# A change to a kernel

A Trainium2 kernel in raw Bass. Each change is traced through the code before it is run; then its result is given, and at the end why.

## The inputs

From the reference program:

~~~python
D_MODEL = 1024
BATCH = 1
SEQ = 2048
DEPTH = 1
DEC_BATCH = 8
DEC_SEQ = 1
PAST_LEN = 16384
PAGE_SIZE = 128
D_A = D_MODEL // 2
D_B = D_MODEL // 2
D_MIX = D_A + D_B
N_POOL = 4
POOL_WINDOWS = (2, 4, 8, 16)
POOL_GC = D_A // N_POOL
POOL_BUF = max(POOL_WINDOWS) - 1
HEAD_DIM = 128
N_HEADS_B = D_B // HEAD_DIM
D_QKV = 3 * D_B
CONV_K = 4
GDN_CHUNK = 64
D_IN = 2 * D_A + D_QKV + D_B + 2 * N_HEADS_B
EPS = 1e-6
kernel_name = 'hybrid_pool_gdn_decoder_step'
_drawn_inputs = setup_inputs
def setup_inputs(seed: int = 0) -> dict:
    key = jax.random.key(seed)
    ks = jax.random.split(key, 20)
    def nrm(k, shape, s):
        return jax.random.normal(k, shape, jnp.float32) * s
    dt = jnp.exp(jax.random.uniform(ks[16], (DEPTH, N_HEADS_B), jnp.float32, math.log(1e-3), math.log(1e-1)))
    return {
        'x_prompt': nrm(ks[0], (BATCH, SEQ, D_MODEL), 1.0),
        'x_sample': nrm(ks[1], (DEC_BATCH, DEC_SEQ, D_MODEL), 1.0),
        'c_prompt': nrm(ks[2], (BATCH, D_MODEL), 1.0),
        'c_sample': nrm(ks[3], (DEC_BATCH, D_MODEL), 1.0),
        'state_pool': nrm(ks[4], (DEPTH, DEC_BATCH, POOL_BUF, D_A), 1.0),
        'state_conv': nrm(ks[5], (DEPTH, DEC_BATCH, CONV_K - 1, D_QKV), 1.0),
        'state_ssm': nrm(ks[6], (DEPTH, DEC_BATCH, N_HEADS_B, HEAD_DIM, HEAD_DIM), 0.05),
        'w_ada': nrm(ks[7], (DEPTH, D_MODEL, 3 * D_MODEL), 0.1 * D_MODEL ** -0.5),
        'b_ada': nrm(ks[8], (DEPTH, 3 * D_MODEL), 0.01),
        'pre_norm_w': 1.0 + nrm(ks[9], (DEPTH, D_MODEL), 0.05),
        'post_norm_w': 1.0 + nrm(ks[10], (DEPTH, D_MODEL), 0.05),
        'w_in': nrm(ks[11], (DEPTH, D_MODEL, D_IN), D_MODEL ** -0.5),
        'conv_w': nrm(ks[12], (DEPTH, CONV_K, D_QKV), CONV_K ** -0.5),
        'pool_w': nrm(ks[13], (DEPTH, N_POOL, POOL_GC, POOL_GC), POOL_GC ** -0.5),
        'pool_scale': 1.0 + nrm(ks[14], (DEPTH, D_A), 0.05),
        'a_log': jnp.log(jax.random.uniform(ks[15], (DEPTH, N_HEADS_B), jnp.float32, 1.0, 16.0)),
        'dt_bias': dt + jnp.log(-jnp.expm1(-dt)),
        'o_norm_w': 1.0 + nrm(ks[17], (DEPTH, HEAD_DIM), 0.05),
        'w_out': nrm(ks[18], (DEPTH, D_MIX, D_MODEL), D_MIX ** -0.5),
    }
def setup_inputs(seed=0):
    import zlib
    import numpy as np
    out = dict(_drawn_inputs(seed))
    spreads = {}
    factors = {'post_norm_w': 8.0, 'pool_scale': 8.0, 'o_norm_w': 8.0}
    for name, (base, spread) in spreads.items():
        noise = np.random.default_rng([zlib.crc32(name.encode()), seed]).standard_normal(out[name].shape)
        drawn = base * np.exp(spread * noise) if base else spread * noise
        out[name] = __import__('jax').numpy.asarray(drawn.astype(out[name].dtype))
    for name, factor in factors.items():
        out[name] = (out[name] * factor).astype(out[name].dtype)
    return out
~~~

## The kernel

This version passes the check below. Parts that the changes do not touch are left out, as marked.

~~~python
from contextlib import ExitStack
import concourse.bass as bass
from concourse import mybir
F32 = mybir.dt.float32
F32R = mybir.dt.float32r
BF16 = mybir.dt.bfloat16
ALU = mybir.AluOpType
ACT = mybir.ActivationFunctionType
AX = mybir.AxisListType
P = 128
DM = 1024
KT = DM // P
SEQ = 2048
BT = 512
NB = SEQ // BT
C = 128
NC = BT // C
H = 4
NQ = 12
# ... lines 20 to 22 left out
NS = 8
NW = 32
OUT = 24
EPS = 1e-6
BS = 32
NBK = P // BS
LEVELS = (32, 64)
NL = len(LEVELS)
# ... lines 31 to 33 left out
PARTS = 8 * (OUT - NQ)
HEAD = 28
# ... lines 36 to 42 stand in the diff
WS = 3
# ... lines 44 to 57 left out
    def __init__(self, sem, per, step=1, credit=None, at=0, turns=1):
        self.sem, self.per, self.step = sem, per, step
        self.credit = per if credit is None else credit
        self.at, self.turns = at, turns
# ... lines 62 to 67 left out
    for sc, q, at in ((r - 1, 0, 0), (r - 2, 3, 3), (r - 1, 1, 2), (r - 1, 2, 4)):
# ... lines 69 to 75 left out
        sc, q = scan_step(r, p)
# ... lines 77 to 89 left out
def pool_after(n):
    if n >= PARTS or n % 8 != 7:
# ... lines 92 to 100 stand in the diff
def absent(kind, it):
    return (kind in FIRST_JOBS and it != 0) or (kind == "xf" if it == NB - 1 else kind in SAMPLE_JOBS)
def psum_jobs(it):
    jobs = []
# ... lines 105 to 121 left out
    for slot, (c, p, sc, q, parts) in enumerate(PLAN):
# ... lines 123 to 141 left out
        if sc is not None:
            jobs += {0: [("ks", sc), ("qs", sc)], 1: [("u", sc)], 2: [("mv", sc), ("su", sc)],
                     3: [("ot", sc)]}[q]
            if sc == NC - 1 and q == 2:
                jobs += [("out", 0), ("out", 1)]
# ... lines 147 to 154 stand in the diff
            jobs.append(("so", 1))
# ... lines 156 to 160 left out
    jobs = [(kind, n) for kind, n in jobs if not absent(kind, it)]
# ... lines 162 to 172 left out
    return jobs, banks
# ... lines 174 to 181 stand in the diff
    out = []
    for slot, (c, p, sc, q, parts) in enumerate(PLAN):
        for n in parts:
            out += {0: ["pg2"], 32: ["pg3"], 64: ["pg4a", "pg4"]}.get(n, [])
        for name, at in SAMPLE_SLOT.items():
# ... lines 187 to 191 left out
    for slot, (c, p, sc, q, parts) in enumerate(PLAN):
        for n in parts:
            out += [f"pj{NQ + n // 8}"] if n < PARTS and n % 8 == 0 else []
        for name, job in (("conv", "silu"), ("gate", "z_tanh")):
# ... lines 196 to 203 left out
    return out
# ... lines 205 to 211 stand in the diff
    ctx = ExitStack()
    with ctx:
        def sb(name, shape, dt=F32):
            return ctx.enter_context(nc.sbuf_tensor(name, shape, dt))
        def over(name, base, offset, shape, dt=F32):
            return nc.alloc_sbuf_tensor_at(name, shape, dt, offset=base + offset)
# ... lines 218 to 220 left out
        def event(name, per, step=1, credit=None):
            return Event(ctx.enter_context(nc.semaphore(name)), per, step, credit)
        def chain(name, per, *steps):
            shared = ctx.enter_context(nc.semaphore(name))
            return [Event(shared, per, at=i, turns=len(steps)) for i in range(len(steps))]
        def sem(name):
            return ctx.enter_context(nc.semaphore(name))
        KB = 1024
# ... lines 229 to 246 left out
        hhi = over("hhi", rd, 0, [P, KT, BT], F32R)
        hlo = over("hlo", rd, 16 * KB, [P, KT, BT], F32R)
        re_ = region("region_e", 40 * KB)
        rf = region("region_f", 4 * KB)
        htmp = over("htmp", rf, 0, [P, 2, BT])
# ... lines 252 to 258 stand in the diff
        spt = over("spt", rw, 0, [2 * NS, WR, BT])
        xb = over("xb", re_, 24 * KB, [P, 4, DM])
        tmpa = sb("tmpa", [P, 2, BT])
        raw = sb("raw", [P, RAW, BT + CK - 1])
        ru = region("region_u", 4224)
# ... lines 264 to 269 stand in the diff
        rp = region("region_p", 4 * KB)
        pooled = over("pooled", rp, 0, [P, 2, BT])
# ... lines 272 to 281 left out
        pair = sb("pair", [2 * NS, NS])
# ... lines 283 to 285 left out
        ident = sb("ident", [P, P])
        upper = sb("upper", [P, P])
        ones = sb("ones", [P, P])
        dmask = sb("dmask", [P, P])
        lmask = sb("lmask", [P, NL, P])
# ... lines 291 to 298 stand in the diff
        ftab = sb("ftab", [P, NG, 16])
# ... lines 300 to 306 left out
        rows9 = [t[0:1 + NS, j] for t in (tmpa, pooled) for j in range(2)]
        ssx = sb("ssx", [P, 4]); rx0 = sb("rx0", [P, 4]); rx = sb("rx", [P, 4])
# ... lines 309 to 315 stand in the diff
        ssb = sb("ssb", [P, 8, NC])
        kk1 = sb("kk1", [P, NC, H]); kk2 = sb("kk2", [P, NC, H]); bb = sb("bb", [P, NC, H]); bke = sb("bke", [P, NC, H])
# ... lines 318 to 324 stand in the diff
        pbuf = over("pbuf", rf, 1152, [P, PB, NG, NS])
        pj = over("pj", rf, 3072, [P, 24, NS])
        gvb = over("gvb", rf, 3840, [P, NS, 2, H])
# ... lines 328 to 330 left out
        kq = over("kq", rg, 1536, [P, NS, H, 2])
        zs, ym = over("zs", rg, 1792, [P, 8, NS]), over("ym", rg, 2048, [P, 8, NS])
        pls = over("pls", rg, 2304, [P, NG, NS])
# ... lines 334 to 339 stand in the diff
        kept = nc.dram_tensor("kept_w", (NW, P, 2 * DM), F32, kind="Internal").ap()
# ... lines 341 to 345 left out
        def spread(e, c):
# ... lines 347 to 353 left out
        PREW, PSC, ONW, NEA, DTB = 0, 8, 12, 13, 17
        acc = [ctx.enter_context(nc.psum_tensor(f"acc{i}", [P, BT], F32)) for i in range(2)]
        ring = [ctx.enter_context(nc.psum_tensor(f"ring{i}", [P, BT], F32)) for i in range(BANKS)]
        def bank(kind, n=0):
            return ring[JOB_BANK[now[0]][JOB_AT[now[0]][kind, n]]]
# ... lines 359 to 363 left out
        def heads(t):
            return t[:, :].rearrange("p (h c) -> p h c", h=H)
        def bc(col, n=C):
# ... lines 367 to 392 left out
        raw_f, hist_in, hist_out = event("raw_f", NQ), event("hist_in", NQ), event("hist_out", NQ)
# ... lines 394 to 401 stand in the diff
        tanh_f, z_f = event("tanh_f", 8), event("z_f", 8)
        u_f, u_in, u_out, u_add, win_f = (event("u_f", 4), event("u_in", 4), event("u_out", 4),
                                          event("u_add", 10), event("win_f", 4))
        pooled_f, ya_f = event("pooled_f", 4), event("ya_f", 4)
        kt_f, d_e = (event(n, NC) for n in ("kt_f", "d_e"))
        rv_f, d_1, d_2, d_b, lt_f, mt_f, y_0, x_0 = (
            event(n, NC) for n in ("rv_f", "d_1", "d_2", "d_b", "lt_f", "mt_f", "y_0", "x_0"))
        sub_f = event("sub_f", SUBS)
        ld_f, lb_f, yx_f = event("ld_f", NBK), event("lb_f", 1), event("yx_f", 2)
# ... lines 411 to 424 left out
        job = {kind: event("job_" + kind, per_job.get(kind, NC)) for kind in dict.fromkeys(k for jobs in JOBS for k, _ in jobs)
               if kind not in FIRST_JOBS}
# ... lines 427 to 430 left out
        s_const, s_prm, s_prm2, s_prm3, s_pre = (sem(n) for n in ("s_const", "s_prm", "s_prm2", "s_prm3", "s_pre"))
        s_cact, s_mod, s_modc, s_rows, s_tr, s_trc, s_row, s_rowc = (sem(n) for n in (
            "s_cact", "s_mod", "s_modc", "s_rows", "s_tr", "s_trc", "s_row", "s_rowc"))
        s_cin, s_ident, s_half, s_htmp, s_gate, gate_out = (sem(n) for n in (
# ... lines 435 to 438 left out
        pool_held, pe_held = sem("pool_held"), sem("pe_held")
# ... lines 440 to 442 left out
        def done(who, step):
            return sample_sem[who], SAMPLE_STEPS[who].index(step) + 1
        def step(who, name):
            assert SAMPLE_STEPS[who][taken[who]] == name, (who, name, SAMPLE_STEPS[who][taken[who]])
            taken[who] += 1
# ... lines 448 to 454 stand in the diff
        def bank_free(eng, it, kind, n=0, *needs):
            assert now[0] == max(it, 0)
            before, late, of = JOB_AT[now[0]][kind, n], False, now[0]
            while True:
                before -= 1
                if before < 0:
                    late, of = True, max(it - 1, 0)
                    before = len(JOBS[of]) - 1
                if JOB_BANK[of][before] == JOB_BANK[now[0]][JOB_AT[now[0]][kind, n]]:
                    break
            needs = list(needs)
            pk, pn = JOBS[of][before]
            if pk == "out":
                pn = 4 * (pn // 2) + 2 + pn % 2
            if pk in SAMPLE_JOBS:
                eng.wait_ge(*sample_reader[pk](pn))
            elif pk in FIRST_JOBS:
                eng.wait_ge(*first_reader[pk](pn))
            elif not (late and it is PROLOGUE):
                needs += [(ev, pn - ev.per if late else pn) for ev in reader[pk]]
            latest = {}
            for ev, m in needs:
                if ev.sem not in latest or ev.rank(m) > latest[ev.sem][0]:
                    latest[ev.sem] = ev.rank(m), ev, m
            for _, ev, m in latest.values():
                eng.wait_ge(*ev(it, m))
        PROLOGUE, LAST = -1, NB - 1
# ... lines 482 to 494 left out
        def _(sp):
# ... lines 496 to 537 left out
                    sp.dma_start(a["y"][it, t], ytok[:, t]).then_inc(y_out.sem, 16)
# ... lines 539 to 544 stand in the diff
                             (vec[:, NEA:NEA + 4], a["a_log"].to_broadcast([P, H])),
                             (vec[:, DTB:DTB + 4], a["dt_bias"].to_broadcast([P, H])),
# ... lines 547 to 652 left out
        def _(act):
# ... lines 654 to 689 left out
            def tile(it, t):
                act.wait_ge(*proj(it, t))
                if t < NQ:
                    act.wait_ge(*conv(it, t - RAW))
                    act.wait_ge(*hist_out(it, t - RAW))
                    nc.scalar.activation(raw[:, t % RAW, CK - 1:], acc[t % 2][:], ACT.Copy).then_inc(raw_f.sem, 1)
                else:
                    kind, n = tile_kind(t)
                    if kind == "z":
                        if n == 0:
                            act.wait_ge(*job["ss"](it, 7))
                            act.wait_ge(*job["ss"](it, 6))
                        act.wait_ge(*z_f(it, n - 2))
                        nc.scalar.activation(tmpa[:, n % 2], acc[t % 2][:], ACT.Tanh, scale=0.5).then_inc(tanh_f.sem, 1)
# ... lines 704 to 709 stand in the diff
            def split_cols(cols):
                nc.scalar.activation(yhi[:, 4:8, cols], y32[:, 4:8, cols], ACT.Copy).then_inc(yhi_f.sem, 1)
            def split_y(it, m):
                act.wait_ge(*ya_f(it, m))
# ... lines 714 to 867 left out
        def front_xn(dve, it, tiles=range(4)):
# ... lines 869 to 871 left out
        def front_lo(dve, it, m):
            dve.wait_ge(*h_hi(it, m))
            nc.vector.tensor_tensor(hlo[:, m], htmp[:, m % 2], hhi[:, m].bitcast(F32), ALU.subtract).then_inc(h_lo.sem, 1)
# ... lines 875 to 881 stand in the diff
            nc.vector.memset(st[:], 0.0)
# ... lines 883 to 892 left out
            for hf in range(2):
# ... lines 894 to 896 left out
                for e in range(2):
                    dve.wait_ge(s_tr, 2 * hf + 2)
                    of = slice(8 * e + 4 * hf, 8 * e + 4 * hf + 4)
                    col = 36 * e
# ... lines 901 to 911 left out
                        row_copy(2)
# ... lines 913 to 921 stand in the diff
            dve.wait_ge(*done("pe", "hs"))
# ... lines 923 to 925 left out
            nc.vector.tensor_tensor(hs[:], hs[:], mod[:, 0:8, 1:1 + NS], ALU.add).then_inc(*step("dve", "h"))
            dve.wait_ge(*done("dve", "h"))
# ... lines 928 to 936 stand in the diff
                dve.wait_ge(s_prm3, 32)
                nc.vector.tensor_tensor(grow[:, cols], grow[:, cols], bank("ada", m)[0:1 + NS, :], ALU.add).then_inc(s_trc, 1)
# ... lines 939 to 982 left out
                nc.vector.tensor_tensor(md(c), heads(bank("gb", c)), bc(gcs[:, 0, c]), ALU.subtract).then_inc(d_1.sem, 1)
# ... lines 984 to 1064 left out
                nc.vector.tensor_copy(ys[:, hf * BT:(hf + 1) * BT], bank("so", hf)[0:NS, :]).then_inc(*step("dve", f"ys{hf}"))
            def sample_slot(it, slot):
                def s(name):
                    return step("dve", name)
                def after(name, who="dve"):
                    dve.wait_ge(*done(who, name))
                if slot == SAMPLE_SLOT["spread"]:
                    after("sb0", "pe")
                    nc.vector.tensor_copy(gvb[:].rearrange("p s a h -> p (s a h)"), bank("sb")[:, 0:64]).then_inc(*s("gvb"))
# ... lines 1074 to 1079 left out
                    nc.vector.tensor_tensor(ct[:], pj[:, 0:NQ], taps(CK - 1), ALU.mult).then_inc(*s("cv0"))
# ... lines 1081 to 1085 left out
                if slot == SAMPLE_SLOT["square"]:
                    after("silu", "act")
                    nc.vector.tensor_tensor(sqs[:, 0:8], cs[:, 0:8], cs[:, 0:8], ALU.mult).then_inc(*s("sq0"))
                    nc.vector.tensor_tensor(sqs[:, 8:12], cs[:, 0:4], cs[:, 4:8], ALU.mult).then_inc(*s("sq1"))
# ... lines 1090 to 1102 stand in the diff
                if slot == SAMPLE_SLOT["delta"]:
                    after("rk", "pool")
# ... lines 1105 to 1107 left out
                    nc.vector.tensor_tensor(dl[:, 0], dl[:, 0], rk[:, 1], ALU.mult).then_inc(*s("d2"))
                    after("d2")
                    nc.vector.tensor_tensor(dl[:, 0], cs[:, 8:12], dl[:, 0], ALU.subtract).then_inc(*s("d3"))
                    after("d3")
                    nc.vector.tensor_tensor(dl[:, 0], dl[:, 0], be, ALU.mult).then_inc(*s("d4"))
                    after("d4")
                    nc.vector.tensor_tensor(dps, dl[:, 0], rk[:, 1], ALU.mult).then_inc(*s("d5"))
                    after("d5")
                    nc.vector.tensor_tensor(dl[:, 0], dps, sst[:, 8:12], ALU.mult).then_inc(*s("o0"))
                    after("o0")
                    nc.vector.tensor_tensor(dl[:, 1], dl[:, 1], dl[:, 0], ALU.add).then_inc(*s("o1"))
                    after("o1")
# ... lines 1120 to 1126 stand in the diff
                                            ALU.mult).then_inc(*s("ms0"))
# ... lines 1128 to 1157 left out
                        nc.vector.scalar_tensor_tensor(out=ym[:, g], in0=bank("spl")[:, g * NS:(g + 1) * NS],
                                                       scalar=vec[:, PSC + g:PSC + g + 1], in1=zs[:, 4 + g], op0=ALU.mult,
                                                       op1=ALU.mult).then_inc(*s("yma" if g == 3 else f"ym{g}"))
# ... lines 1161 to 1166 left out
                def s(name):
                    return step("dve", name)
# ... lines 1169 to 1184 left out
                nc.vector.tensor_tensor(ssm[:, m], ssm[:, m], heads(bank("sop", m)), ALU.add).then_inc(*s(f"sn{m}"))
            def gated(it, t):
                zmul(it, t)
                g = tile_kind(t)[1] - 4
                if g >= 0:
                    dve.wait_ge(*job["pool"](it, g))
                    dve.wait_ge(*z_f(it, 4 + g))
                    nc.vector.scalar_tensor_tensor(out=y32[:, g], in0=bank("pool", g)[:], scalar=vec[:, PSC + g:PSC + g + 1],
                                                   in1=y32[:, g], op0=ALU.mult, op1=ALU.mult).then_inc(ya_f.sem, 1)
# ... lines 1194 to 1206 stand in the diff
                        dve.wait_ge(*g_sp(it, -1))
                        nc.vector.tensor_tensor(ga[:], bank("gt")[:, 0:32].rearrange("p (c e) -> p c e", c=NC)[:, :, 4:8],
# ... lines 1209 to 1213 left out
                    if t == GATES + 2:
                        dve.wait_ge(*g_l(it, 0))
                        dve.wait_ge(*g_y(it, 0))
                        nc.vector.scalar_tensor_tensor(out=gsp[:], in0=ga[:], scalar=0.0, in1=gl1[:], op0=ALU.max,
                                                       op1=ALU.add).then_inc(g_sp.sem, 1)
# ... lines 1219 to 1234 stand in the diff
                        decay(it, c)
                    if t == SUMS + 3:
                        dve.wait_ge(*ss_ev(it, 3))
# ... lines 1238 to 1252 left out
                    if last:
# ... lines 1254 to 1256 left out
                            nc.vector.tensor_tensor(g8[:, 1], bank("sg")[0:NS, 4:8], vec[0:NS, DTB:DTB + 4], ALU.add
                                                    ).then_inc(*step("dve", "g_a"))
                        if t == 5:
                            dve.wait_ge(*done("act", "g_ln"))
                            nc.vector.tensor_scalar(g8[:, 6], g8[:, 0], 0.5, 0.5, ALU.mult, ALU.add).then_inc(*step("dve", "g_beta"))
                            nc.vector.scalar_tensor_tensor(out=g8[:, 3], in0=g8[:, 1], scalar=0.0, in1=g8[:, 2], op0=ALU.max,
                                                           op1=ALU.add).then_inc(*step("dve", "g_sp"))
                            dve.wait_ge(*done("dve", "g_sp"))
                            nc.vector.tensor_tensor(g8[:, 4], g8[:, 3], vec[0:NS, NEA:NEA + 4], ALU.mult
# ... lines 1266 to 1271 stand in the diff
                                                        ident[0:NS, 0:NS].unsqueeze(2).to_broadcast([NS, NS, H]), ALU.mult
                                                        ).then_inc(*step("dve", f"g_d{e}"))
                dve.wait_ge(*b_f(it, 0))
# ... lines 1275 to 1443 left out
        def _(pool):
# ... lines 1445 to 1467 left out
            def u_tile(it, t):
                g = tile_kind(t)[1]
                u = ubuf[:, g % 2]
                pool.wait_ge(*pooled_f(it, g - 2))
# ... lines 1472 to 1477 stand in the diff
                pool.wait_ge(*u_f(it, g))
                held(pool)
                nc.gpsimd.tensor_copy(uhist[:, g], u[:, BT:BT + PB]).then_inc(u_out.sem, 1)
                src, base = u, g * (g + 1) // 2
                for s in range(g + 1):
# ... lines 1483 to 1492 left out
                    nc.gpsimd.tensor_tensor(dst[:, lo:], src[:, lo:], src[:, lo - (1 << s):BT + PB - (1 << s)],
                                            ALU.add).then_inc(u_add.sem, 1)
                    src = dst
                pool.wait_ge(*u_add(it, base + g))
# ... lines 1497 to 1503 stand in the diff
                for t in range(NQ):
                    split_lo(it, t)
                pool.wait_ge(*ss_ev(it, 7))
# ... lines 1507 to 1515 left out
                for slot, (c, p, sc, q, parts) in enumerate(PLAN):
# ... lines 1517 to 1527 left out
                    for n in parts:
                        if n % 8 == 7 and tile_kind(NQ + n // 8)[0] == "u":
# ... lines 1530 to 1535 stand in the diff
                        pool.wait_ge(*done("dve", "sst1"))
                        pool.wait_ge(*done("pool", "half"))
# ... lines 1538 to 1566 left out
        def _(pe):
# ... lines 1568 to 1629 left out
            def tile(it, t, part=None):
                hi, lo, w = hhi, hlo, wsl[:, slot(it, t)]
                ks = range(KT) if part is None else range(part, part + 1)
                for k in ks:
                    if k == 0:
                        if it:
                            pe.wait_ge(*weights_in(it, t))
                        tile_reader(pe, it, t)
                    if not it and k % (KT // 2) == 0:
                        pe.wait_ge(*split_done(t, 2 * k // KT))
                    if t == 0:
                        pe.wait_ge(*h_lo(it, k - 8))
                    nc.tensor.matmul(acc[t % 2][:], w[:, 0, k], hi[:, k], start=(k == 0), stop=False)
                    nc.tensor.matmul(acc[t % 2][:], w[:, 0, k], lo[:, k], start=False, stop=False)
                    last = nc.tensor.matmul(acc[t % 2][:], w[:, 1, k], hi[:, k], start=False, stop=(k == KT - 1))
                if ks[-1] == KT - 1:
                    last.then_inc(proj.sem, 1)
# ... lines 1647 to 1674 left out
            def four(it, kind, i, left, right, *needs, n=C, rows=slice(0, P)):
                bank_free(pe, it, kind, i, *needs)
                if rows != slice(0, P):
                    pe.nop().then_inc(pe_held, 1)
                for h in range(H):
                    last = nc.tensor.matmul(bank(kind, i)[rows, h * n:(h + 1) * n], left(h), right(h), start=True, stop=True)
                last.then_inc(job[kind].sem, 1)
# ... lines 1682 to 1691 left out
                    nc.tensor.matmul(bank("sp", t)[0:2 * NS, 0:P], hs2[:, k], w[:, 0, k], start=(k == 0), stop=False)
                    last = nc.tensor.matmul(bank("sp", t)[0:NS, 0:P], hs2[:, k, 0:NS], w[:, 1, k], start=False, stop=(k == KT - 1))
# ... lines 1694 to 1700 left out
                    last = nc.tensor.matmul(bank("sc", g)[:, j * NS:(j + 1) * NS], spt[:, g % WR, j * P:(j + 1) * P], pair[:],
                                            start=True, stop=True)
# ... lines 1703 to 1718 left out
            def sample_slot(it, slot):
# ... lines 1720 to 1724 left out
                    nc.tensor.matmul(bank("sb")[:, 0:64], ones[0:NS, :], gdg[:].rearrange("p s e -> p (s e)"), start=True,
                                     stop=True).then_inc(*step("pe", "sb0"))
                if slot == SAMPLE_SLOT["sums"]:
                    bank_free(pe, it, "s2")
# ... lines 1729 to 1741 stand in the diff
                    pe.wait_ge(*done("dve", "d5"))
                    nc.tensor.transpose(bank("dt")[0:32, 0:P], kq[:, :, :, 0].rearrange("p s h -> p (s h)"), ident[:])
# ... lines 1744 to 1747 left out
                    nc.tensor.matmul(bank("son")[:, 0:32], ones[:], dl[:, 3].rearrange("p h s -> p (h s)"), start=True,
                                     stop=True).then_inc(*step("pe", "son0"))
# ... lines 1750 to 1753 left out
                        last = nc.tensor.matmul(bank("spl")[:, g * NS:(g + 1) * NS], poolw[:, g], pls[:, g], start=True, stop=True)
# ... lines 1755 to 1759 left out
                    last = nc.tensor.matmul(bank("sop", m)[:, h * P:(h + 1) * P], krow[:, m * H + h], drow[:, 1], start=True,
                                            stop=True)
                last.then_inc(*step("pe", f"sop{m}"))
            def block_of(it, last=False):
                enter(it)
                for t in range(NQ):
                    if last:
                        if t == 0:
                            pe.wait_ge(*done("dve", "hl"))
                            pe.wait_ge(s_pre, 4)
                        sample_tile(it, t)
                    if it == 0 and t == 0:
# ... lines 1772 to 1796 stand in the diff
                        bank_free(pe, it, "ss", t - SUMS, (sq, t - SUMS))
                        for c in range(NC):
                            mm = nc.tensor.matmul(bank("ss", t - SUMS)[:, c:c + 1], tmpa[:, (t - SUMS) % 2, c * C:(c + 1) * C],
                                                    ones[:, 0:1], start=True, stop=True)
                        mm.then_inc(job["ss"].sem, 1)
                    if last and t == 2:
                        bank_free(pe, it, "sg")
                        for k in range(KT):
# ... lines 1805 to 1811 stand in the diff
                if it == 0:
                    gate_rows_of(0)
                    gate_rows_of(1)
                for slot, (c, p, sc, q, parts) in enumerate(PLAN):
# ... lines 1816 to 1826 left out
                    if c is not None:
# ... lines 1828 to 1831 left out
                        elif p % 2:
# ... lines 1833 to 1837 left out
                            else:
                                four(it, "w", i, lambda h: lt[0:sz, c, h, sz:], lambda h: xv[0:sz, h, 0:sz], x_ready, n=sz,
                                     rows=slice(sz, P))
# ... lines 1841 to 1892 left out
def layouts(i):
# ... lines 1894 to 1906 left out
    for s in LEVELS[:-1]:
# ... lines 1908 to 1916 stand in the diff
        "w_ada": f("w_ada")[0].reshape(KT, P, 6, BT).transpose(2, 1, 0, 3)[[0, 2, 1, 3, 4, 5]],
# ... lines 1918 to 1966 left out
~~~

## The check

Each version is built for the chip and then run in the instruction-level simulator with its race detector on. The run must end, and the outputs must be finite and agree with the reference within bounds. A version can fail by a data race, a semaphore race, a deadlock, NaN or inf, wrong values, a read of memory that it has not written, or a refusal by the build. The simulator fills memory that was never written with NaN and refuses most reads of bytes that still belong to an earlier tile.

## Change 1, to the kernel above

~~~diff
--- before.py
+++ after.py
@@ -36,7 +36,7 @@
 LAST_PART = NC * NPREP + 3
 FRONT = (NC - 1) * NPREP - 1
 XN_FROM = FRONT + 3
-GATES = 1
+GATES = 0
 SUMS = 2
 RAW = 3
 BANKS = 6
@@ -92,9 +92,9 @@
         return None
     kind, z = TILES[n // 8]
     return z - 4 if kind == "z" and z >= 4 else None
-SAMPLE_SLOT = {"spread": 0, "conv": 1, "square": 2, "sums": 4, "root": 5, "delta": 6, "rows": 8, "mean": 8, "joined": 22, "gate": 22, "pool": 22,
+SAMPLE_SLOT = {"spread": 0, "conv": 1, "square": 2, "state": 3, "kvcopy": 3, "sums": 4, "root": 5, "delta": 6, "rows": 8, "mean": 8, "joined": 22, "gate": 22, "pool": 22,
                "pooled": 23, "mixed": 23}
-SAMPLE_JOBS = ("sp", "sc", "so", "sg", "sb", "s2", "kv", "dt", "son", "spl", "sgt", "sop")
+SAMPLE_JOBS = ("sp", "sc", "so", "sg", "sb", "s2", "kv", "kvt", "dt", "son", "spl", "sgt", "sop")
 FIRST_JOBS = ("ada", "grow")
 GATE_ROW = {1: 0, 2: 1}
 GROW_AT = {4: 0, 5: 1}
@@ -147,8 +147,8 @@
             if sc == NC - 1 and q == 3:
                 jobs += [("so", 0), ("sp", OUT), ("sp", OUT + 1)]
         jobs += [("grow", GROW_AT[slot])] if slot in GROW_AT else []
-        jobs += {"joined": [("sc", OUT // 4 - 1)], "spread": [("sb", 0)], "sums": [("s2", 0), ("kv", 0)], "rows": [("dt", 0), ("son", 0)], "pooled": [("spl", 0)]}.get(
-            next((n for n, at in SAMPLE_SLOT.items() if at == slot and n in ("spread", "joined", "sums", "rows", "pooled")), None), [])
+        jobs += {"joined": [("sc", OUT // 4 - 1)], "spread": [("sb", 0)], "state": [("kv", 0)], "sums": [("s2", 0), ("kvt", 0)], "rows": [("dt", 0), ("son", 0)], "pooled": [("spl", 0)]}.get(
+            next((n for n, at in SAMPLE_SLOT.items() if at == slot and n in ("spread", "joined", "state", "sums", "rows", "pooled")), None), [])
     for m in range(8):
         jobs.append(("xf", m))
         if m == 4:
@@ -174,8 +174,8 @@
 JOBS, JOB_BANK = zip(*(psum_jobs(it) for it in range(NB)))
 JOB_AT = [{job: n for n, job in enumerate(jobs)} for jobs in JOBS]
 def sample_plan_steps():
-    steps = {"spread": ["gvb"], "conv": ["cv0", "cv1", "cv2", "cv3", "cv4", "cv5", "cv6"], "square": ["sq0", "sq1", "kq0", "kq1"],
-             "root": ["sst0", "sst1", "d0", "d1"], "delta": ["d2", "d3", "d4", "d5", "o0", "o1", "o2"],
+    steps = {"spread": ["gvb"], "conv": ["cv0", "cv1", "cv2", "cv3", "cv4", "cv5", "cv6"], "square": ["sq0", "sq1", "kq0", "kq1", "km"],
+             "kvcopy": ["kvr"], "root": ["sst0", "sst1", "d0", "d1"], "delta": ["d2", "d3", "d4", "d5", "o0", "o1", "o2"],
              "mean": ["drow", "ms0", "ms1", "ms2"], "gate": ["zs", "on", "ymb"],
              "pool": [f"pl{i}" for i in range(9)], "mixed": ["ym0", "ym1", "ym2", "yma", "yh", "yl"],
              "joined": ["pg5a", "pg5"]}
@@ -205,7 +205,7 @@
 SAMPLE_STEPS = {
     "pe": ["hs"] + [f"{kind}{n}" for kind, n in JOBS[-1] if kind in SAMPLE_JOBS and kind != "so"],
     "act": ["x_sq"] + sample_act_steps() + ["y_sq"],
-    "pool": ["rx0", "rx", "half", "rk", "rstd", "ry0", "ry"],
+    "pool": ["rx0", "rx", "clear", "half", "rk", "rstd", "ry0", "ry"],
     "dve": (["xn", "h0", "h", "hh", "hl"] + ["g_a", "pg0", "g_beta", "g_sp", "g_g", "pg1", "g_d0", "g_d1"] + sample_plan_steps() + sample_out_steps() + ["ys1", "yn", "yr"]),
 }
 def layer_kernel(nc, a):
@@ -252,7 +252,7 @@
         rg = region("region_g", 4 * KB)
         cacc = over("cacc", rg, 0, [P, 2, BT])
         rh = region("region_h", 2 * KB)
-        gsb = over("gsb", rh, 0, [8, BT])
+        gsb = over("gsb", rh, 0, [16, BT])
         wsl = over("wsl", re_, 0, [P, WS, 2, KT, P], F32R)
         rw = region("region_w", 6 * KB)
         wraw = over("wraw", rw, 0, [P, WR, KT // 2, P])
@@ -264,6 +264,8 @@
         ubuf = over("ubuf", ru, 0, [P, 2, BT + PB])
         xt = over("xt", ru, 0, [P, BS, HW])
         ld = over("ld", ru, 2 * KB, [P, NC * H, BS])
+        km = over("km", ru, 0, [P, NS * H, 16])
+        kvr = over("kvr", ru, 2 * KB, [16, H, P])
         rv_ = region("region_v", 4224)
         win = over("win", rv_, 0, [P, 2, BT + PB])
         stmp = over("stmp", rv_, 0, [P, 144])
@@ -291,8 +293,9 @@
         gpw = sb("gpw", [P, DM])
         poolw = sb("poolw", [P, NG, P])
         wgr = sb("wgr", [P, KT, 8])
-        wgh = sb("wgh", [P, KT, 8], F32R)
-        wgl = sb("wgl", [P, KT, 8], F32R)
+        wg2 = sb("wg2", [P, KT, 16], F32R)
+        gsel = sb("gsel", [48, 8])
+        gpick = sb("gpick", [48, NC], F32R)
         cw = sb("cw", [P, NQ, CK])
         vec = sb("vec", [P, 64])
         bada = sb("bada", [P, 16])
@@ -309,7 +312,7 @@
         ssy = sb("ssy", [P, 4, 2]); ry0 = sb("ry0", [P, 4]); ry = sb("ry", [P, 4])
         half = sb("half", [P, 16]); mhalf = sb("mhalf", [P, 16])
         ga = sb("ga", [P, NC, H]); gab = sb("gab", [P, NC, H]); gl1 = sb("gl1", [P, NC, H])
-        gsp = sb("gsp", [P, NC, H]); gg = sb("gg", [P, NC, H])
+        gsp = sb("gsp", [P, NC, H]); gg = sb("gg", [P, 3, NC, H])
         btt = sb("btt", [P, NC, H]); beta = sb("beta", [P, NC, H])
         gcs = sb("gcs", [P, 2, NC, H]); eg = sb("eg", [P, 2, NC, H])
         gd = sb("gd", [P, NC, H]); ekg = sb("ekg", [P, NC, H])
@@ -318,7 +321,7 @@
         sk0 = sb("sk0", [P, NC, H]); sk = sb("sk", [P, NC, H]); odb = sb("odb", [P, NC, H])
         oss = sb("oss", [P, H]); on0 = sb("on0", [P, H]); on = sb("on", [P, H])
         hs = sb("hs", [P, KT, NS])
-        g8, gdg, s8 = sb("g8", [NS, 8, H]), sb("gdg", [NS, NS, 2 * H]), sb("s8", [NS, 8])
+        g8, s8 = sb("g8", [NS, 8, H]), sb("s8", [NS, 8])
         xrow = gpw[0:NS, :]
         ssm = over("ssm", re_, 24 * KB, [P, NS, H, P])
         cbuf = over("cbuf", rf, 0, [P, CK - 1, NQ, NS])
@@ -334,6 +337,9 @@
         rk = over("rk", rg, 2432, [P, 2, H, NS])
         dl = over("dl", rg, 2688, [P, 4, H, NS])
         spw = over("spw", rg, 3200, [P, NS * H])
+        grow4 = over("grow4", rh, 0, [48, H, C], F32R)
+        gsum = over("gsum", rp, 0, [48, C], F32R)
+        gdg = over("gdg", rh, KB, [NS, NS, 2 * H])
         drow = over("drow", rh, 0, [NS * H, 2, P])
         krow = over("krow", rd, 0, [NS * H, NS * H, P])
         xs, gr8, ys = (over(n, rd, (16 + 4 * j) * KB, [NS, DM]) for j, n in enumerate(("xs", "gr8", "ys")))
@@ -394,8 +400,8 @@
         conv_a, conv, silu = event("conv_a", 3 * NQ), event("conv", NQ), event("silu", NQ)
         sq = event("sq", 8)
         ss_ev = event("ss_ev", 8)
-        g_c, g_y, g_b, g_sp, g_g, gc_f, g_d, k_1, k_2, b_f, bke_f = chain(
-            "dve_factors", 1, "g_c", "g_y", "g_b", "g_sp", "g_g", "gc_f", "g_d", "k_1", "k_2", "b_f", "bke_f")
+        g_c, g_y, g_b, g_sp, g_g, g_h, g_r, g_x, gc_f, g_d, k_1, k_2, b_f, bke_f = chain(
+            "dve_factors", 1, "g_c", "g_y", "g_b", "g_sp", "g_g", "g_h", "g_r", "g_x", "gc_f", "g_d", "k_1", "k_2", "b_f", "bke_f")
         g_t, g_ab, g_e, g_l, g_eg, g_ekg = chain("act_factors", 1, "g_t", "g_ab", "g_e", "g_l", "g_eg", "g_ekg")
         sk_0, sk_f, odb_0, ry_f, ftab_f = chain(
             "pool_factors", 1, "sk_0", "sk_f", "odb_0", "ry_f", "ftab_f")
@@ -448,7 +454,7 @@
             return sample_sem[who], 1
         sample_reader = {"so": lambda n: done("dve", f"ys{n}"), "sp": lambda n: done("act", f"pj{n}"), "sc": lambda n: done("dve", f"pg{n}"), "sg": lambda n: done("dve", "g_a"),
                          "sb": lambda n: done("dve", "gvb"), "s2": lambda n: done("dve", "sst1"),
-                         "kv": lambda n: done("dve", "d1"), "dt": lambda n: done("dve", "drow"),
+                         "kv": lambda n: done("dve", "kvr"), "kvt": lambda n: done("dve", "d1"), "dt": lambda n: done("dve", "drow"),
                          "son": lambda n: done("dve", "ms0"), "spl": lambda n: done("dve", "yma"),
                          "sop": lambda n: done("dve", f"sn{n}")}
         first_reader = {"ada": lambda n: (s_trc, 2 * n + 1), "grow": lambda n: (s_rowc, n + 1)}
@@ -539,6 +545,7 @@
             for n in range(WR):
                 raw_half(n)
             modulation(3)
+            sp.dma_start(gsel[:], a["gsel"]).then_inc(s_const, 16)
             for dst, src in ((upper, a["upper"]), (dmask, a["dmask"]), (lmask, a["lmask"])):
                 sp.dma_start(dst[:], src).then_inc(s_const, 16)
             for dst, src in ((vec[:, PSC:PSC + 4], a["pool_scale"]), (vec[:, ONW:ONW + 1], a["o_norm"]),
@@ -704,6 +711,8 @@
                     else:
                         act.wait_ge(*pooled_f(it, n - 2))
                         act.wait_ge(*u_out(it, n - 2))
+                        if it is LAST and n == 0:
+                            act.wait_ge(*done("pe", "kvt0"))
                         if n == 0:
                             act.wait_ge(*yx_f(it, 0))
                         nc.scalar.activation(ubuf[:, n % 2, PB:], acc[t % 2][:], ACT.Copy).then_inc(u_f.sem, 1)
@@ -875,7 +884,7 @@
         @block.vector
         def _(dve):
             enter(PROLOGUE)
-            for ev in (hist_in, hist_out, conv_a, conv, ss_ev, g_c, g_y, g_sp, g_g, g_b, gc_f, g_d, k_1, k_2, b_f, bke_f, z_f, pooled_f, ya_f,
+            for ev in (hist_in, hist_out, conv_a, conv, ss_ev, g_c, g_y, g_sp, g_g, g_b, g_h, g_r, g_x, gc_f, g_d, k_1, k_2, b_f, bke_f, z_f, pooled_f, ya_f,
                        rv_f, d_1, d_2, d_b, lt_f, mt_f, y_0, x_0, lb_f, sub_f, yx_f, y_l, x_l, w_f, r_f, ao_f, ve_f, s_f, o_f, o_n, o_s, yb_f,
                        ylo_f, ytok_f, ry_0, yr_f):
                 dve.nop().then_inc(ev.sem, ev.per)
@@ -913,9 +922,11 @@
             dve.wait_ge(*done("pool", "rx"))
             nc.vector.tensor_scalar(xrow, xrow, s8[:, 2:3], None, ALU.mult).then_inc(*step("dve", "xn"))
             dve.wait_ge(s_prm2, 144)
-            nc.vector.tensor_copy(wgh[:], wgr[:]).then_inc(s_pre, 1)
+            nc.vector.tensor_copy(wg2[:, :, 0:8], wgr[:]).then_inc(s_pre, 1)
             dve.wait_ge(s_pre, 2)
-            nc.vector.tensor_tensor(wgl[:], wgr[:], wgh[:].bitcast(F32), ALU.subtract).then_inc(s_pre, 1)
+            nc.vector.tensor_tensor(wg2[:, :, 8:16], wgr[:], wg2[:, :, 0:8].bitcast(F32), ALU.subtract).then_inc(s_pre, 1)
+            dve.wait_ge(s_ident, 16)
+            nc.vector.tensor_tensor(pair[:], ident[0:2 * NS, 0:NS], ident[0:2 * NS, NS:2 * NS], ALU.add).then_inc(s_pre, 1)
             dve.wait_ge(s_cact, 2)
             nc.vector.tensor_scalar(vec[:, NEA:NEA + 4], vec[:, NEA:NEA + 4], -1.0, None, ALU.mult)
             nc.vector.tensor_scalar(vec[:, PSC:PSC + 5], vec[:, PSC:PSC + 5], 0.5, None, ALU.mult)
@@ -928,9 +939,8 @@
             nc.vector.tensor_copy(hs2[:, :, 0:NS], hs[:]).then_inc(*step("dve", "hh"))
             dve.wait_ge(*done("dve", "hh"))
             nc.vector.tensor_tensor(hs2[:, :, NS:], hs[:], hs2[:, :, 0:NS].bitcast(F32), ALU.subtract).then_inc(*step("dve", "hl"))
-            dve.wait_ge(s_const, 48)
-            dve.wait_ge(s_ident, 16)
-            nc.vector.tensor_tensor(pair[:], ident[0:2 * NS, 0:NS], ident[0:2 * NS, NS:2 * NS], ALU.add).then_inc(s_pre, 1)
+            dve.wait_ge(s_const, 64)
+            nc.vector.tensor_copy(gpick[:], gsel[:, 0:NC]).then_inc(s_pre, 1)
             def gate_row(m):
                 cols = slice(m * BT, (m + 1) * BT)
                 dve.wait_ge(s_gate, m + 1)
@@ -1090,13 +1100,21 @@
                     for e in range(2):
                         nc.vector.tensor_copy(kq[:, :, :, e].rearrange("p s h -> p h s"), cs[:, 4 * e:4 * e + 4]
                                               ).then_inc(*s(f"kq{e}"))
+                    after("clear", "pool")
+                    after("kq1")
+                    own = km[:].rearrange("p (g n) c -> p g (n c)", g=H).rearrange("p g (x e) -> p g x e", e=2)[:, :, 0:64:9]
+                    nc.vector.tensor_copy(own, kq[:].rearrange("p s h e -> p (s h) e").rearrange("p (g n) e -> p g n e", g=H)
+                                          ).then_inc(*s("km"))
+                if slot == SAMPLE_SLOT["kvcopy"]:
+                    after("kv0", "pe")
+                    nc.vector.tensor_copy(kvr[:], heads(bank("kv"))[0:16]).then_inc(*s("kvr"))
                 if slot == SAMPLE_SLOT["root"]:
                     after("s20", "pe")
                     nc.vector.tensor_scalar(sst[:, 0:8], bank("s2")[:, 0:64].rearrange("p (t s) -> p t s", t=8), EPS, None,
                                             ALU.add).then_inc(*s("sst0"))
                     nc.vector.tensor_copy(sst[:, 8:12].rearrange("p t s -> p (t s)"), bank("s2")[:, 64:96]).then_inc(*s("sst1"))
-                    after("kv0", "pe")
-                    t0, t1 = (bank("kv")[:, 0:64].rearrange("p (s h e) -> p e h s", s=NS, h=H)[:, e] for e in range(2))
+                    after("kvt0", "pe")
+                    t0, t1 = (bank("kvt")[:, 0:64].rearrange("p (s h e) -> p e h s", s=NS, h=H)[:, e] for e in range(2))
                     eg_ = gvb[:, :, 1].rearrange("p s h -> p h s")
                     nc.vector.tensor_tensor(dl[:, 0], t0, eg_, ALU.mult).then_inc(*s("d0"))
                     nc.vector.tensor_tensor(dl[:, 1], t1, eg_, ALU.mult).then_inc(*s("d1"))
@@ -1120,7 +1138,7 @@
                     nc.vector.tensor_tensor(dl[:, 3], dl[:, 1], dl[:, 1], ALU.mult).then_inc(*s("o2"))
                 if slot == SAMPLE_SLOT["mean"]:
                     after("dt0", "pe")
-                    dve.wait_ge(*job["gt"](it, 0))
+                    dve.wait_ge(*job["gb"](it, NC - 1))
                     nc.vector.tensor_copy(drow[:].rearrange("p a c -> p (a c)"), bank("dt")[0:32, 0:256]).then_inc(*s("drow"))
                     after("son0", "pe")
                     nc.vector.tensor_scalar(rk[:, 0], bank("son")[:, 0:32].rearrange("p (h s) -> p h s", h=H), 1.0 / P, None,
@@ -1194,13 +1212,31 @@
             def block_of(it, last=False):
                 enter(it)
                 for t in range(NQ):
+                    if t == GATES + 3:
+                        dve.wait_ge(*job["gc"](it, 0))
+                        dve.wait_ge(*job["gb"](it, -1))
+                        dve.wait_ge(*job["pool"](it, -1))
+                        nc.vector.tensor_copy(gsum[:], bank("gc")[0:48, C:2 * C]).then_inc(g_h.sem, 1)
+                        dve.wait_ge(*g_h(it, 0))
+                        nc.vector.tensor_tensor(gsum[32:48], bank("gc")[32:48, C:2 * C], gsum[32:48].bitcast(F32),
+                                                ALU.subtract).then_inc(g_r.sem, 1)
+                        dve.wait_ge(*g_r(it, 0))
+                        nc.vector.tensor_tensor(grow4[:], gsum[:].bitcast(F32).unsqueeze(1).to_broadcast([48, H, C]),
+                                                gsel[:, 4:8].unsqueeze(2).to_broadcast([48, H, C]),
+                                                ALU.mult).then_inc(g_x.sem, 1)
+                        dve.wait_ge(*g_eg(it, -1))
+                        dve.wait_ge(*d_1(it, -1))
+                        nc.vector.tensor_copy(gcs[:].rearrange("p a c h -> p (a c h)"), bank("gc")[:, 0:32]).then_inc(gc_f.sem, 1)
+                        dve.wait_ge(*gc_f(it, 0))
+                        dve.wait_ge(*g_ekg(it, -1))
+                        nc.vector.tensor_tensor(gd[:], gcs[:, 1], gcs[:, 0], ALU.subtract).then_inc(g_d.sem, 1)
                     if t == 8:
                         blocks(it)
                     convolve(it, t)
                     if t == GATES:
                         dve.wait_ge(*job["gates"](it, 0))
-                        dve.wait_ge(*job["gt"](it, -1))
-                        nc.vector.tensor_copy(gsb[:], bank("gates")[0:8, :]).then_inc(g_c.sem, 1)
+                        dve.wait_ge(*job["gb"](it, -1))
+                        nc.vector.tensor_copy(gsb[:], bank("gates")[0:16, :]).then_inc(g_c.sem, 1)
                     if t == GATES + 1:
                         dve.wait_ge(*job["gt"](it, 0))
                         dve.wait_ge(*g_t(it, 0))
@@ -1219,16 +1255,9 @@
                         dve.wait_ge(*g_sp(it, 0))
                         dve.wait_ge(*job["gc"](it, -1))
                         dve.wait_ge(*job["gb"](it, -1))
-                        nc.vector.tensor_tensor(gg[:], gsp[:], vec[:, NEA:NEA + 4].unsqueeze(1).to_broadcast([P, NC, H]),
+                        nc.vector.tensor_tensor(gg[:], gsp[:].unsqueeze(1).to_broadcast([P, 3, NC, H]),
+                                                vec[:, NEA:NEA + 4].unsqueeze(1).unsqueeze(1).to_broadcast([P, 3, NC, H]),
                                                 ALU.mult).then_inc(g_g.sem, 1)
-                    if t == GATES + 3:
-                        dve.wait_ge(*job["gc"](it, 0))
-                        dve.wait_ge(*g_eg(it, -1))
-                        dve.wait_ge(*d_1(it, -1))
-                        nc.vector.tensor_copy(gcs[:].rearrange("p a c h -> p (a c h)"), bank("gc")[:, 0:32]).then_inc(gc_f.sem, 1)
-                        dve.wait_ge(*gc_f(it, 0))
-                        dve.wait_ge(*g_ekg(it, -1))
-                        nc.vector.tensor_tensor(gd[:], gcs[:, 1], gcs[:, 0], ALU.subtract).then_inc(g_d.sem, 1)
                     if SUMS <= t < SUMS + 8:
                         stat(it, t - SUMS)
                     for c in GB_AT.get(t, ()):
@@ -1266,6 +1295,7 @@
                                                     ).then_inc(*step("dve", "g_g"))
                         if t == 10:
                             dve.wait_ge(*done("act", "g_eg"))
+                            dve.wait_ge(*job["gb"](it, NC - 1))
                             for e, row in enumerate((6, 5)):
                                 nc.vector.tensor_tensor(gdg[:, :, e * H:(e + 1) * H],
                                                         g8[:, row].unsqueeze(1).to_broadcast([NS, NS, H]),
@@ -1472,6 +1502,8 @@
                 pool.wait_ge(*u_out(it, g - 2))
                 if g == 0:
                     pool.wait_ge(*yx_f(it, 0))
+                if it is LAST and g == 0:
+                    pool.wait_ge(*done("pe", "kvt0"))
                 held(pool)
                 nc.gpsimd.tensor_copy(u[:, 0:PB], uhist[:, g]).then_inc(u_in.sem, 1)
                 pool.wait_ge(*u_in(it, g))
@@ -1497,7 +1529,7 @@
                 pool.wait_ge(*ftab_f(it, -1))
                 nc.gpsimd.tensor_tensor(src[:, PB:PB + 16], src[:, PB:PB + 16], ftab[:, g], ALU.mult).then_inc(win_f.sem, 1)
             pool.wait_ge(s_prm2, 144)
-            pool.wait_ge(s_const, 48)
+            pool.wait_ge(s_const, 64)
             pool.wait_ge(s_pre, 1)
             def block_of(it, last=False):
                 enter(it)
@@ -1530,6 +1562,9 @@
                             u_tile(it, NQ + n // 8)
                     if slot == FRONT + 2 and not last:
                         front_rx(pool, it)
+                    if last and slot == 0:
+                        pool.wait_ge(*pooled_f(it, -1))
+                        nc.gpsimd.memset(km[:], 0.0).then_inc(*step("pool", "clear"))
                     if last and slot == SAMPLE_SLOT["root"]:
                         pool.wait_ge(*silu(it, NQ - 1))
                         nc.gpsimd.memset(spw[:], -0.5).then_inc(*step("pool", "half"))
@@ -1729,13 +1764,19 @@
                     pe.wait_ge(*done("dve", "sq1"))
                     nc.tensor.matmul(bank("s2")[:, 0:96], ones[:], sqs[:].rearrange("p t s -> p (t s)"), start=True,
                                      stop=True).then_inc(*step("pe", "s20"))
+                    bank_free(pe, it, "kvt")
+                    pe.wait_ge(*done("dve", "kvr"))
+                    for g in range(H):
+                        last = nc.tensor.transpose(bank("kvt")[:, g * 16:(g + 1) * 16], kvr[:, g], ident[0:16, 0:16])
+                    last.then_inc(*step("pe", "kvt0"))
+                if slot == SAMPLE_SLOT["state"]:
                     bank_free(pe, it, "kv")
-                    pe.wait_ge(*done("dve", "kq1"))
+                    pe.wait_ge(*done("dve", "km"))
                     pe.wait_ge(sm_ssm, 16)
-                    for s in range(NS):
-                        for h in range(H):
-                            col = 2 * (s * H + h)
-                            last = nc.tensor.matmul(bank("kv")[:, col:col + 2], ssm[:, s, h], kq[:, s, h], start=True, stop=True)
+                    for n in range(NS * H):
+                        g, j = divmod(n, NS)
+                        last = nc.tensor.matmul(bank("kv")[0:16, g * P:(g + 1) * P], km[:, n], ssm[:, n // H, n % H],
+                                                start=(j == 0), stop=(j == NS - 1))
                     last.then_inc(*step("pe", "kv0"))
                 if slot == SAMPLE_SLOT["rows"]:
                     bank_free(pe, it, "dt")
@@ -1772,25 +1813,28 @@
                         first_tiles()
                     elif it or t > 1:
                         tile(it, t)
-                    if it == 0 and t == 2:
-                        pe.wait_ge(s_const, 48)
+                    if it == 0 and t == GATES + 1:
+                        pe.wait_ge(s_const, 64)
+                        pe.wait_ge(s_pre, 4)
                     if t == GATES:
                         bank_free(pe, it, "gates")
                         for k in range(KT):
-                            nc.tensor.matmul(bank("gates")[0:8, :], wgh[:, k], hhi[:, k], start=(k == 0), stop=False)
-                            nc.tensor.matmul(bank("gates")[0:8, :], wgh[:, k], hlo[:, k], start=False, stop=False)
-                            mm = nc.tensor.matmul(bank("gates")[0:8, :], wgl[:, k], hhi[:, k], start=False,
-                                                    stop=(k == KT - 1))
+                            nc.tensor.matmul(bank("gates")[0:16, :], wg2[:, k], hhi[:, k], start=(k == 0), stop=False)
+                            mm = nc.tensor.matmul(bank("gates")[0:16, :], wg2[:, k], hlo[:, k], start=False,
+                                                  stop=(k == KT - 1))
                         mm.then_inc(job["gates"].sem, 1)
                     if t == GATES + 1:
                         bank_free(pe, it, "gt", 0, (g_c, 0))
                         pe.nop().then_inc(pe_held, 1)
                         for c in range(NC):
-                            mm = nc.tensor.transpose(bank("gt")[:, c * 8:(c + 1) * 8], gsb[:, c * C:(c + 1) * C], ident[0:8, 0:8])
+                            mm = nc.tensor.matmul(bank("gt")[:, c * 8:(c + 1) * 8], gsb[:, c * C:(c + 1) * C], pair[:],
+                                                  start=True, stop=True)
                         mm.then_inc(job["gt"].sem, 1)
                     if t == GATES + 3:
                         bank_free(pe, it, "gc", 0, (g_g, 0))
-                        g16 = gg[:].rearrange("p c h -> p (c h)")
+                        g16 = gg[:, 0].rearrange("p c h -> p (c h)")
+                        nc.tensor.matmul(bank("gc")[0:48, C:2 * C], gg[:].rearrange("p e c h -> p (e c h)"), upper[:],
+                                         start=True, stop=True)
                         nc.tensor.matmul(bank("gc")[:, 0:16], upper[:], g16, start=True, stop=True)
                         nc.tensor.matmul(bank("gc")[:, 16:32], ones[:], g16, start=True, stop=True).then_inc(job["gc"].sem, 1)
                     if SUMS <= t < SUMS + 8:
@@ -1805,7 +1849,12 @@
                             mm = nc.tensor.matmul(bank("sg")[0:NS, 0:8], hs[:, k], wgr[:, k], start=(k == 0), stop=(k == KT - 1))
                         mm.then_inc(*step("pe", "sg0"))
                     for c in GB_AT.get(t, ()):
-                        four(it, "gb", c, lambda h: gg[:, c, h:h + 1].to_broadcast([P, C]), lambda h: upper[:], (g_g, 0))
+                        if it == 0 and c == 0:
+                            pe.wait_ge(s_pre, 5)
+                        bank_free(pe, it, "gb", c, (g_x, 0))
+                        pe.nop().then_inc(pe_held, 1)
+                        nc.tensor.matmul(bank("gb", c)[:], gpick[:, c:c + 1].to_broadcast([48, P]),
+                                         grow4[:].rearrange("p h c -> p (h c)"), start=True, stop=True).then_inc(job["gb"].sem, 1)
                     for c in KK_AT.get(t, ()):
                         s = slice(c * C, (c + 1) * C)
                         four(it, "kk", c, lambda h: cq[:, h, s], lambda h: cq[:, h, s], (silu, 3))
@@ -1908,9 +1957,12 @@
         lm.append((j[:, None] // (2 * s) == j[None, :] // (2 * s)) & (j[:, None] // s > j[None, :] // s))
     cnt = np.minimum(np.arange(16)[None] + 1, 2 << np.arange(NG)[:, None])
     ftab = (2 << np.arange(NG))[:, None] / cnt
+    pick = np.tile(np.concatenate([np.eye(NC).repeat(H, 0), np.tile(np.eye(H), (NC, 1))], 1), (3, 1)).astype(np.float32)
+    pick[16:32] = 0.0
     return {
         "x": x,
         "epar": (j[:, None] % BS // HW == np.arange(2)[None]).astype(np.float32),
+        "gsel": pick,
         "c_all": np.concatenate([f("c_prompt"), f("c_sample")]).T.reshape(KT, P, 1 + NS).transpose(1, 0, 2),
         "w": np.concatenate([tiles(np.concatenate([k, q, v, zb, za, u], 1))[order], w_out]),
         "w_gate": w_in[:, 3072:].reshape(KT, P, 8).transpose(1, 0, 2),
~~~

### Trace

1. The diff in order.
- `GATES` 1→0: gate work runs one tile earlier.
- `SAMPLE_SLOT` gains state and kvcopy (3). Job "kvt" is added, "kv" moves to slot 3, and steps km, kvr and clear appear.
- `gsb` grows to 16 rows. `km` and `kvr` go over `region_u`.
- `wgh`/`wgl` become `wg2`; `gsel` and `gpick` are new; `gg` gets three copies.
- `gdg` and `grow4` go over `region_h`, `gsum` over `region_p`.
- The dve_factors chain gains g_h, g_r, g_x.
- A fourth `s_const` DMA raises its waits to 64. `pair` is built earlier and `gpick` takes `s_pre` to 5.
- `ubuf` writers wait for kvt0; `gdg` and `drow` wait for gb.
- DVE's GATES+3 block moves ahead of `convolve`. PE gates, gt, gc, gb, kv and kvt change.
- The host adds `pick`.

2. Gates. Each k accumulates `wg2[:, k]` (16 columns) against hi, then lo. Rows 0–7 hold whi·h and rows 8–15 wlo·h. `gsb` is [16, 512] and gt multiplies [16,128] slices by `pair` [16,8], the sum of two shifted identities, so hi and lo are added. The columns c*8..c*8+8 are the old ones. The extra wlo·hlo term is tiny.

3. Does GATES = 0 drop a wait on `wg2` in iteration 0? At t=0 PE runs `first_tiles()`, and at t=1 no tile is issued (`elif it or t > 1`). The old gates at t=1 therefore followed the same instructions that now precede t=0; SUMS starts at 2. No printed wait stood between. Closed relative to the old stream; the inner waits of `first_tiles` are left out.

4. `pair` for gt: PE at t = GATES+1 = 1 waits `s_pre` 4. DVE's `wait_ge(s_pre, 2)` follows its first copy, so one increment precedes; `wg2` hi makes 2, lo 3, `pair` 4, `gpick` 5. PE waits 5 before the first gb. Both agree. `s_const` gets gsel, upper, dmask, lmask: 4·16 = 64, and DVE, Pool and PE all wait for 64. The wait now stands before tile 2 instead of after it; DVE's path to `pair` no longer needs `hs`. No cycle shows in printed lines.

5. Cumulative rows. `gg` [P,3,4,4] flattens to 48 columns, so `bank("gc")[0:48, 128:256]` holds three copies of the 16 cumulative rows, beside columns 0:32. The bank has 512 columns. Three single start/stop matmuls share it; a later start clears bits, not data, per the Trainium skill's PSUM page, and nothing accumulates across them. DVE rounds to `gsum`, waits g_h, subtracts in rows 32:48 (one PSUM input, both operands starting at 32), waits g_r, then multiplies by `gsel[:, 4:8]`. Host rows 16:32 are zero, rows 0:16 pick hi, rows 32:48 lo. gb with `gpick[:, c:c+1]` gives hi + lo for chunk c, head h in columns h*128: what the four old matmuls gave.

6. The chain order is g_g, g_h, g_r, g_x, gc_f, g_d, k_1. DVE issues g_g at t=2, the moved block at the head of t=3, and the factors after `SUMS + 3` = 5. The prologue credits each new event once. The gc bank's last DVE read is the gcs copy, after the two gsum reads on one FIFO queue.

7. Can the moved block deadlock? DVE at t=3 waits gc before `convolve(it, 3)`. PE at t=3 runs tile 3, whose accumulator needs ACT's tile 1, then waits g_g from DVE t=2, and issues gc before `ss` 1. ACT's tile 3 needs conv 0, already issued. No cycle.

8. `region_h`: gsb 16×2 KiB, grow4 48×2 KiB, gdg at 1024–1280, drow 0–1024. gsb's next write waits gb(it,-1), so grow4's readers are done. grow4's write follows DVE's own wait on gt at t=1, so gsb's readers are done. gdg waits gb(it,3) at t=10, issued after DVE's decay loop for that tile; the GB_AT table is left out. drow also waits gb(it,3) and does not overlap gdg.

9. `gsum` lies over the first 512 bytes of `pooled`. The previous readers are closed by `job["pool"](it, -1)`. The next writers of pooled signal pooled_f, which DVE credits; they come after DVE's wait for gb, whose matmuls wait g_x. The `rows9` transposes were awaited through s_tr by DVE in the prologue.

10. `km` index test: `own` views 128 elements per group as 64 pairs and takes x = 0, 9, …, 63; x = 9j is element 18j = 16j + 2j, so n=j gets columns 2j, 2j+1. kv accumulates n = 8g+j, j = 0..7, into rows 0:16, columns g*128. First: n=0 start; n=7 stop; n=8 starts the next columns after group 0 is complete; last n=31 is s=7, h=3. kvt puts (g, 2j+e) in column 16g+2j+e = 2n+e, matching `(s h e)` in root. All 512 km elements are written: memset, then 64 by DVE after clear.

11. `region_u`: km 0–2048, kvr 2048–4096, under ubuf, xt and ld. Is the Pool memset ordered behind this iteration's xt and ld? Pool waits only `pooled_f(it, -1)` at the memset. But it passed `ss_ev(it, 7)` earlier; DVE counts that event for stat 7, at t=9 or later, behind `blocks(it)` at t=8 in strict FIFO. Previous ubuf readers are covered by pooled_f. Later ubuf writers, ACT and Pool, wait kvt0, PE's last read of kvr; kv0's reads of km come earlier still. Closes, with the body of `blocks` left out.

12. Does waiting for kvt0 at u tile 0 block ACT before silu, which km needs? That depends on the tile order, which is left out. z tile 0 waits `ss` 6 and 7, as a tile just after the NQ tiles would, which suggests u is not first. kvcopy and state share slot 3 as mean and rows share slot 8. PE step order follows JOBS: kv (slot 3), s2, kvt (slot 4), as coded. Pool order rx, clear, half also matches.

13. The forecast is a pass. The riskiest new access is the memset of `km` over xt, closed by `ss_ev(it, 7)`. Left over: a deadlock if the unseen tile order puts u 0 before slot 4.

Verdict before the run: it passes the check (chance of passing: 75 in 100).

### Result

The version failed with a data race.

~~~text
RaceCondition: Single-core race (core 0)
WRITE(km_75) without proper synchronization with prior op READ(xt_73) which is DVE instruction #1084, but this WRITE is only synchronized with DVE instructions through #1083.
Prior Instruction I-4920 : DVE TensorTensor wait:S[sub_f]>=272 out=[dt.float32@stmp_78_set:[[144, 128], [1, 96]]] in=[dt.float32@lb_80_set+768:[[1024, 128], [1, 24], [0, 4]], dt.float32@xt_73_set+396:[[512, 128], [0, 24], [1, 4]]] op=AluOpType.mult  update:S[sub_f]++1
Current Instruction I-6061 :  PL Memset wait:S[pooled_f]>=16 out=[dt.float32@km_75_set:[[512, 128], [1, 512]]] mode=Const constant=0  update:S[sample_pool]++1
~~~

## Trying a fix

Step 11 looked at this overlap and wrongly called it closed by `ss_ev(it, 7)`. `km` and `xt` both start at byte 0 of `region_u` and fill 2 KiB. The current instruction is Pool's memset, waiting for `pooled_f` 16: a credit of 4 plus three blocks of 4, so it covers only earlier ubuf readers. The prior one is DVE #1084, a substitution product reading `xt`, itself waiting for `sub_f` 272; Pool knows DVE only through #1083. Hence this read follows whatever Pool's waits counted, and the substitution likely runs past stat 7. The change's new memset set it off. The repair must order it after this block's last `xt` use. `yx_f(it, 0)` is what both ubuf writers, ACT and Pool, await before overwriting these bytes. `kvr` follows through clear, km and kv0.

~~~diff
--- before.py
+++ after.py
@@ -1565,4 +1565,5 @@
                     if last and slot == 0:
                         pool.wait_ge(*pooled_f(it, -1))
+                        pool.wait_ge(*yx_f(it, 0))
                         nc.gpsimd.memset(km[:], 0.0).then_inc(*step("pool", "clear"))
                     if last and slot == SAMPLE_SLOT["root"]:
~~~

The memset then follows the same DVE event that already protects the ubuf writes over `xt`. No count, step or space changes. The risk is a deadlock if DVE signals `yx_f` only after slot 2, where it waits for clear, or if its substitution needs Pool work placed after slot 0. Chunk preparation likely needs the block inverses early, which weighs against this. A reader of `xt` behind the first `yx_f` signal, or another race hidden by this one, may remain. Chance of passing: 72 in 100.

The patched version passed the check.

The run confirms that the memset of `km` no longer races and that the added wait brings no deadlock; the patched version was not run on a chip. The wait cures the fault and keeps the whole change. It gives up only clearing `km` before DVE signals `yx_f`. That the substitution runs past stat 7 was a guess at left-out lines, and marked likely. The lines that signal `yx_f` are also left out, so that its first signal follows every read of `xt` rests on the passing run and on the waits of the `ubuf` writers, not on printed code. The clear could instead be issued by DVE, after DVE itself has waited for `yx_f(it, 0)`.

## Why change 1 failed

The rule that decides the case comes from the message: a write needs an order after every earlier read of the same bytes, whichever engine reads them. The Trainium skill's architecture page calls unsynchronized access by independent engines a real hazard. Before the change, the next writers of `region_u`, ACT and Pool at the first u tile, both waited for `yx_f(it, 0)`. A chip could zero live `xt` values; not run.

The trace in hindsight. Step 11 asked the right question but closed it with "behind `blocks(it)` at t=8". That assumed the call issues every `xt` read, though its body is left out.

Printed code warned against it. Pool's `u_tile` runs in the same slot loop, after `ss_ev(it, 7)`, and still waits for `yx_f(it, 0)` when `g == 0`. If `ss_ev` had released both `xt` and `ld`, which lie under `ubuf`, that wait would not be needed. The memset was an earlier writer of the same bytes without it. Step 13 repeated the false closure as the line that makes the access safe.

Step 12's leftover deadlock does not occur: the patched version keeps the same `kvt0` waits and its run ended.

To carry over. When a change puts a new, earlier writer over a reused region, compare its waits with those the existing first writers of that region carry; a guard they keep (`yx_f` here) and the new writer lacks must be added, unless another order already puts the new write after the accesses that it guards. A call whose body is unseen does not show such an order.
